# A change to a kernel

A Trainium2 kernel in raw Bass. Each change is traced through the code before it is run; then its result is given, and at the end why.

## The inputs

From the reference program:

~~~python
D_MODEL = 1024
BATCH = 1
SEQ = 2048
DEPTH = 1
GRID_W = 64
CTX_LEN = 256
D_MIX = D_MODEL
D_CONF = D_MIX // 4
D_SC = D_MIX // 4
GLA_HEADS = 4
GLA_DK = D_MIX // 4 // GLA_HEADS
GLA_DV = D_MIX // 2 // GLA_HEADS
GLA_RANK = 16
GLA_TAU = 16.0
GLA_CHUNK = 32
CONF_K = 31
SC_K = 3
N_EXPERTS = 16
EC_FACTOR = 2
D_EXPERT = D_MODEL
EPS = 1e-6
CONF_IN = 2 * D_CONF
GLA_QK = GLA_HEADS * GLA_DK
GLA_V = GLA_HEADS * GLA_DV
SC_IN = 3 * D_SC
OFF_Q = CONF_IN
OFF_K = OFF_Q + GLA_QK
OFF_V = OFF_K + GLA_QK
OFF_AF = OFF_V + GLA_V
OFF_AB = OFF_AF + GLA_RANK
OFF_R = OFF_AB + GLA_RANK
OFF_SC = OFF_R + GLA_V
D_IN = OFF_SC + SC_IN
SPLITS = [OFF_Q, OFF_K, OFF_V, OFF_AF, OFF_AB, OFF_R, OFF_SC]
kernel_name = 'hybrid_conformer_gla_shortconv_ec_moe_dit'
_drawn_inputs = setup_inputs
def setup_inputs(seed: int = 0) -> dict:
    key = jax.random.key(seed)
    ks = jax.random.split(key, 32)
    f32 = jnp.float32
    nrm = lambda k, shape, scale: jax.random.normal(k, shape, f32) * scale
    L = DEPTH
    return {
        'x': nrm(ks[0], (BATCH, SEQ, D_MODEL), 1.0),
        'c': nrm(ks[1], (BATCH, D_MODEL), 1.0),
        'ctx': nrm(ks[2], (BATCH, CTX_LEN, D_MODEL), 1.0),
        'c_ctx': nrm(ks[3], (D_MODEL,), 1.0),
        'ada_w': nrm(ks[4], (L, D_MODEL, 6 * D_MODEL), 0.5 * D_MODEL ** -0.5),
        'ada_b': nrm(ks[5], (L, 6 * D_MODEL), 0.02),
        'norm1_w': 1.0 + nrm(ks[6], (L, D_MODEL), 0.02),
        'norm2_w': 1.0 + nrm(ks[7], (L, D_MODEL), 0.02),
        'w_in': nrm(ks[8], (L, D_MODEL, D_IN), D_MODEL ** -0.5),
        'conf_dw_w': nrm(ks[9], (L, CONF_K, D_CONF), CONF_K ** -0.5),
        'conf_dw_b': nrm(ks[10], (L, D_CONF), 0.02),
        'conf_ln_w': 1.0 + nrm(ks[11], (L, D_CONF), 0.02),
        'conf_ln_b': nrm(ks[12], (L, D_CONF), 0.02),
        'gla_wa_f': nrm(ks[13], (L, GLA_RANK, GLA_QK), GLA_RANK ** -0.5),
        'gla_ba_f': nrm(ks[14], (L, GLA_QK), 0.02),
        'gla_wa_b': nrm(ks[15], (L, GLA_RANK, GLA_QK), GLA_RANK ** -0.5),
        'gla_ba_b': nrm(ks[16], (L, GLA_QK), 0.02),
        'gla_gn_w': 1.0 + nrm(ks[17], (L, GLA_V), 0.02),
        'sc_w': nrm(ks[18], (L, SC_K, D_SC), SC_K ** -0.5),
        'sc_b': nrm(ks[19], (L, D_SC), 0.02),
        'w_out': nrm(ks[20], (L, D_MIX, D_MODEL), D_MIX ** -0.5),
        'router_w': nrm(ks[21], (L, D_MODEL, N_EXPERTS), D_MODEL ** -0.5),
        'exp_w1': nrm(ks[22], (L, N_EXPERTS, D_MODEL, D_EXPERT), D_MODEL ** -0.5),
        'exp_w3': nrm(ks[23], (L, N_EXPERTS, D_MODEL, D_EXPERT), D_MODEL ** -0.5),
        'exp_w2': nrm(ks[24], (L, N_EXPERTS, D_EXPERT, D_MODEL), D_EXPERT ** -0.5),
        'final_norm_w': 1.0 + nrm(ks[25], (D_MODEL,), 0.02),
    }
def setup_inputs(seed=0):
    import zlib
    import numpy as np
    out = dict(_drawn_inputs(seed))
    spreads = {}
    factors = {'ctx': 6.679,
     'c_ctx': 8.0,
     'norm1_w': 6.098,
     'norm2_w': 23.129,
     'conf_dw_b': 64.0,
     'conf_ln_w': 200.0,
     'conf_ln_b': 200.0,
     'gla_wa_f': 3.759,
     'gla_ba_f': 64.0,
     'gla_wa_b': 2.969,
     'gla_ba_b': 64.0,
     'gla_gn_w': 64.0,
     'sc_b': 64.0,
     'final_norm_w': 22.204}
    for name, (base, spread) in spreads.items():
        noise = np.random.default_rng([zlib.crc32(name.encode()), seed]).standard_normal(out[name].shape)
        drawn = base * np.exp(spread * noise) if base else spread * noise
        out[name] = __import__('jax').numpy.asarray(drawn.astype(out[name].dtype))
    for name, factor in factors.items():
        out[name] = (out[name] * factor).astype(out[name].dtype)
    return out
~~~

## The kernel

This version passes the check below. Parts that the changes do not touch are left out, as marked.

~~~python
import math
from contextlib import ExitStack
import concourse.bass as bass
from concourse import mybir
F32 = mybir.dt.float32
F32R = mybir.dt.float32r
BF16 = mybir.dt.bfloat16
F16 = mybir.dt.float16
I32 = mybir.dt.int32
U32 = mybir.dt.uint32
ALU = mybir.AluOpType
ACT = mybir.ActivationFunctionType
AX = mybir.AxisListType
P = 128
D = 1024
KD = D // P
# ... lines 17 to 35 left out
CAP = 256
# ... lines 37 to 40 left out
def mm3(nc, out, w_hi, w_lo, x_hi, x_lo, start, stop):
    nc.tensor.matmul(out, w_hi, x_hi, start=start, stop=False)
    nc.tensor.matmul(out, w_hi, x_lo, start=False, stop=False)
    return nc.tensor.matmul(out, w_lo, x_hi, start=False, stop=stop)
# ... lines 45 to 47 left out
    def sb(name, shape, dt=F32):
        return stack.enter_context(nc.sbuf_tensor(name, shape, dt))
# ... lines 50 to 66 left out
def phase_project(nc, v, sem, block, low, top, tail):
# ... lines 68 to 88 left out
    def area(n):
        return (slice(0, LC), 0, LC) if n == 4 else (slice(n * NB, (n + 1) * NB), LC + n * NB, NB)
# ... lines 91 to 136 left out
        turned_by.append((turned_by[-1] if u else KD) + sum(len(k_steps[u, k]) for k in range(KD)))
    F, B = slice(0, DK), slice(DK, P)
    taps = [CONF_K // 2] + [t for t in range(CONF_K) if t != CONF_K // 2]
    g_tiles, a_tiles = ([i for i, (_, kind) in enumerate(tiles) if kind == k] for k in "ga")
    conv_start = [first[a_tiles[0]] + 5, first[a_tiles[1]] + 5]
    conv_stop = [first[g_tiles[1]] + 1, LAST - 3]
    NPAIR = L // P + 2
    NSTEP = L // P
    with ExitStack() as st:
        sb, _ = alloc(nc, st)
        zbuf, acc = sb("zbuf", [P, L]), sb("acc", [P, L])
        zone = nc.sbuf_base
        kd, qd, vt = sb("kd", [P, NB]), sb("qd", [P, NB]), sb("vt", [P, NB])
        ke, bs, dm, q1, kc, q4, kp = (sb(n, [P, NB]) for n in ("ke", "bs", "dm", "q1", "kc", "q4", "kp"))
        ktok, vtok, ust = (sb(n, [P, 4, P]) for n in ("ktok", "vtok", "ust"))
        pt, ost = sb("pt", [P, 4, P]), sb("ost", [P, NB])
        wab, af = sb("wab", [P, 2, P]), sb("af", [P, NB])
        begin, m_up = sb("begin", [P, NB], BF16), sb("m_up", [P, P])
        lnq = sb("lnq", [P, 1])
        mg, gsum = sb("mg", [P, 2, NB // CH]), sb("gsum", [P, NB // P])
        fac_k, fac_q = sb("fac_k", [P, NB // P, 2]), sb("fac_q", [P, NB // P, 2])
# ... lines 158 to 165 stand in the diff
        def at(name, shape, offset, dt=F32):
            return nc.alloc_sbuf_tensor_at(name, shape, dt, offset=offset)
        AREA = KD * NB * 4
        adaw = [at(f"adaw{i}", [P, KD, 256], low + int(off * AREA)) for i, off in enumerate((2, 2.5, 6, 6.5, 3, 3.5))]
        mrow, junk = at("mrow", [P, 2, 256], low + 7 * AREA), at("junk", [P, D], low + 7 * AREA + AREA // 2)
        swide, pick2 = at("swide", [P, KD, 32], low + AREA), at("pick2", [P, 2], low + AREA + KD * P)
        wraw2 = at("wraw2", [P, KD, P], low + AREA + 2 * KD * P)
        xb = [at(f"xb{i}", [P, D], zone + i * D * 4) for i in range(NX)]
        hf = [at(f"hf{i}", [P, 2 * P], zone + NX * D * 4 + i * D) for i in range(4)]
        madd = [at("madd", [P, D], zone + NX * D * 4), xb[5]]
        spare = zone + (NX + 1) * D * 4
        wa_hi, wa_lo = (at(f"wa_{n}", [P, KD, 32], spare + i * D, F32R) for i, n in enumerate(("hi", "lo")))
        m16, a16, m8, a8 = (at(n, [16, P], spare + i * P * 4) for i, n in enumerate(("m16", "a16", "m8", "a8")))
        m8, a8 = m8[0:8, :], a8[0:8, :]
        raw_rows = v.aff[:, :, :].rearrange("p t e -> p (t e)")
        crow, vrow = raw_rows[0:2 * KD, 0:P], raw_rows[:, P:2 * P]
        n8, mcol = raw_rows[0:8, 0:P], raw_rows[:, P:P + 24]
        small = v.pair_decay[:, :, :].rearrange("p h c -> p (h c)")
        st1, st2 = small[:, 0:16], small[:, 16:32]
        modt = small[:, 32:64].rearrange("p (s j) -> p s j", s=2)
# ... lines 186 to 188 left out
        S = {n: sem("b_" + n) for n in (
            "w_loaded", "w_hi_ready", "w_lo_ready", "multiplied", "act_read", "gate_ready", "z_ready", "tap_added",
# ... lines 191 to 209 left out
      "k_read": (S["k_read"], NJ), "o_read": (S["o_read"], 4 * HEADS),
# ... lines 211 to 233 left out
        def weights_of(i):
            return (wa_hi, wa_lo) if i == 0 else (whi[(i - 1) % 2], wlo[(i - 1) % 2])
# ... lines 236 to 246 left out
        vectors = [
# ... lines 248 to 259 left out
            (vrow[R_AB:R_AB + 16, :], by_row(v.ada_b[0, 0:2 * D])),
# ... lines 261 to 268 left out
        def _(sp):
# ... lines 270 to 275 left out
            def gate_weights(h):
                if h >= 2:
                    sp.wait_ge(S["logits_ready"], 5 * (h - 1))
                for f, (wa, ba) in enumerate(((v.gla_wa_f, v.gla_ba_f), (v.gla_wa_b, v.gla_ba_b))):
                    d = slice(f * DK, (f + 1) * DK)
# ... lines 281 to 331 left out
            def piece(d):
# ... lines 333 to 337 left out
                sp.dma_start(xb[d % 5][:, :], v.ada_w[0, k * P:(k + 1) * P, (2 + j) * D:(3 + j) * D]
# ... lines 339 to 372 left out
            for tile, src in ((a16[:, :], v.ada_b[0, 2 * D:4 * D]), (a8, v.ada_b[0, 4 * D:5 * D]), (n8, v.norm2_w[0])):
                sp.dma_start(tile, by_row(src)).then_inc(S["rows_loaded"], 16)
            for u in range(NSLOT):
# ... lines 376 to 384 left out
                if u == 23:
                    sp.wait_ge(S["rows_ready"], 2)
                    sp.dma_start(by_row(v.modrows[0:2 * D]), m16[:, :]).then_inc(S["rows_stored"], 16)
                    sp.dma_start(by_row(v.modrows[2 * D:3 * D]), m8).then_inc(S["rows_stored"], 16)
# ... lines 389 to 443 left out
        def _(act):
            def split(i):
# ... lines 446 to 449 left out
                nc.scalar.activation(weights_of(i)[0][:, :, 0:m], raw_of(i)[:, :, 0:m], ACT.Copy).then_inc(S["w_hi_ready"], 1)
            def evict(u):
# ... lines 452 to 457 left out
                if kind == "g":
                    wait(act, "tap_added", CONF_K * g_tiles.index(i))
                    nc.scalar.activation(zbuf[:, n * NB:(n + 1) * NB], src, ACT.Copy).then_inc(S["act_read"], 1)
# ... lines 461 to 467 left out
                nc.scalar.activation(stage[slot_of[u]][0:m, 0:w], src,
                                     ACT.Silu if kind == "r" else ACT.Copy).then_inc(S["act_read"], 1)
# ... lines 470 to 479 left out
            def value_rows(j):
# ... lines 481 to 484 left out
                nc.scalar.activation(vtok[:, 0:np_, :], bvk[:, 0:np_ * P], ACT.Copy).then_inc(S["v_read"], 1)
            def exps(j):
# ... lines 487 to 494 left out
                for fac, half, to in ((fac_k, F, 0), (fac_k, B, 1), (fac_q, F, 1), (fac_q, B, 0)):
                    nc.scalar.activation(fac[half, 0:np_, to:to + 1], end[half, :, 1 - to:2 - to], ACT.Exp, scale=1.0 / TAU)
# ... lines 497 to 510 left out
            def key_rows(j):
# ... lines 512 to 514 left out
                nc.scalar.activation(ktok[:, 0:np_, :], bvk[:, 0:np_ * P], ACT.Copy).then_inc(S["k_read"], 1)
            def early_scores(j):
# ... lines 517 to 519 left out
                nc.scalar.activation(pt[:, :, :], bsf[:, :].rearrange("p (j i) -> p j i", i=P), ACT.Copy
                                     ).then_inc(S["early_copied"], 1)
            def update(j):
# ... lines 523 to 525 left out
                nc.scalar.activation(ust[B, 0:np_, :], bu[B, 0:np_ * P], ACT.Copy).then_inc(S["u_read"], 1)
            def outputs(j):
# ... lines 528 to 530 left out
                nc.scalar.activation(ost[:, :], bsf[:, :], ACT.Copy).then_inc(S["o_read"], 1)
# ... lines 532 to 536 left out
            def root(g):
                c = slice(2 * g, 2 * g + 2)
                act.wait_ge(S["squares_ready"], 2 * g + 2)
                nc.scalar.activation(msq[:, c], ssq[:, c], ACT.Ln, bias=v.epsc[:, :], scale=1.0 / D
# ... lines 541 to 543 left out
            def normal(i):
                act.wait_ge(S["roots_ready"], i // 2 + 1)
                nc.scalar.activation(xb[i % NX][:, :], xb[i % NX][:, :], ACT.Copy, scale=rst[:, i:i + 1]
# ... lines 547 to 607 left out
        def _(dve):
            def split(i):
                m = width(i)
                dve.wait_ge(S["w_hi_ready"], i + 1)
                hi, lo = weights_of(i)
                nc.vector.tensor_tensor(lo[:, :, 0:m], raw_of(i)[:, :, 0:m], hi[:, :, 0:m],
                                        ALU.subtract).then_inc(S["w_lo_ready"], 1)
# ... lines 615 to 656 left out
            def decays(j):
# ... lines 658 to 660 left out
                nc.vector.scalar_tensor_tensor(ke[:, 0:w], zb[:, 0:w], 0.0, ke[:, 0:w], ALU.min, ALU.subtract
# ... lines 662 to 671 left out
                for half, mid, end in ((F, CH // 2 - 1, CH - 1), (B, CH // 2, 0)):
                    nc.vector.tensor_copy(mg[half, 0, 0:nch], b3[half, :, mid:mid + 1].rearrange("p c o -> p (c o)"))
                    last = nc.vector.tensor_copy(mg[half, 1, 0:nch], b3[half, :, end:end + 1].rearrange("p c o -> p (c o)"))
                last.then_inc(S["head_products"], 1)
                wait_products(dve, j, "marks")
                nc.vector.tensor_tensor(ch3(ke[:, 0:w]), b3, mg[:, 1, 0:nch].unsqueeze(2).to_broadcast([P, nch, CH]),
                                        ALU.subtract).then_inc(S["head_products"], 1)
                end2 = mg[:, 1, 0:nch].rearrange("p (a e) -> p a e", e=2)
                nc.vector.tensor_tensor(gsum[:, 0:np_], end2[:, :, 0], end2[:, :, 1], ALU.add).then_inc(S["head_products"], 1)
                if lat(j):
                    nc.vector.tensor_tensor(ch3(dm[:, :]), b3, mg[:, 0, :].unsqueeze(2).to_broadcast([P, NB // CH, CH]),
                                            ALU.subtract).then_inc(S["head_products"], 1)
# ... lines 684 to 747 left out
            def split_rows(n):
# ... lines 749 to 754 left out
                nc.vector.tensor_tensor(lo, hf[n % 4][:, :], hi, ALU.subtract).then_inc(S["h_lo_ready"], 1)
# ... lines 756 to 825 left out
        def _(pe):
            def ada(b):
                pe.wait_ge(ada_loaded[b % 6], 16 * (b // 6 + 1))
                wait(pe, "ada_read", b - 2)
                for half in range(2):
                    for g in range(4):
                        rows = slice(32 * g, 32 * g + 32)
                        last = nc.tensor.matmul(bank[b % 3][rows, 0:256], swide[:, 2 * g + half, :],
                                                adaw[b % 6][:, 2 * g + half, :], start=(half == 0), stop=(half == 1))
# ... lines 835 to 857 left out
            def unit(u):
# ... lines 859 to 870 left out
                for k in range(KD):
                    if u < NEARLY and i == 0:
                        pe.wait_ge(S["h_lo_ready"], k + 1 + (0 if n == 4 else KD * (2 * n + 2)))
                    last = mm3(nc, bank[u % NBANK][0:m, 0:w], w_hi[:, k, 0:m], w_lo[:, k, 0:m],
# ... lines 875 to 892 left out
            def scores(j):
# ... lines 894 to 899 left out
                for t in range(4):
                    o = slice(t * P, (t + 1) * P)
                    for early, (half, bk) in enumerate(((F, bsf), (B, bsb))):
                        for e in (0, 1):
                            nc.tensor.matmul(halves(bk[:, o])[:, :, e, :], (kc if e == early else dm)[half, o],
                                             halves(q1[half, o])[:, :, e, :], start=True, stop=True)
                for t in range(4):
                    for early, (half, bk) in enumerate(((F, bsf), (B, bsb))):
                        key, query = (t * P + (0, CH)[early], t * P + (CH, 0)[early])
                        last = nc.tensor.matmul(bk[half, query:query + CH], ke[half, key:key + CH],
                                                bs[half, query:query + CH], start=True, stop=True)
# ... lines 911 to 968 left out
def tail_stage(nc, v, sem, low, high):
    NBK, TILES = L // NB, NB // P
    HALF = D // 2
    NQ = 2 * NT
    def cols(t):
        return slice((t % TILES) * P, (t % TILES + 1) * P)
    def place(start):
        at = [start]
        def take(name, shape, dt=F32):
            tile = nc.alloc_sbuf_tensor_at(name, shape, dt, offset=at[0])
            at[0] += -(-math.prod(shape[1:]) * 4 // 32) * 32
            return tile
        return take, at
    if True:
        AREA = KD * NB * 4
        def area(n, part):
            return place(low + (4 * part + n) * AREA)[0]
        cat = [area(0, i)(f"cat{i}", [P, KD, NB]) for i in range(2)]
        take = area(0, 1)
        sr_first, scu_first = [take(f"srf{i}", [P, NB]) for i in range(2)], take("scuf", [P, 3, NB + 2])
        wo_hi, wo_lo = ([area(1 + i, part)(f"{n}{i}", [P, 4, D], F32R) for i in range(2)]
# ... lines 990 to 997 stand in the diff
        qp = [take(f"qp{i}", [P, NB]) for i in range(2)]
        sq, rs = [take(f"sq{i}", [P, NB]) for i in range(2)], [take(f"rs{i}", [P, NB]) for i in range(2)]
        ones = take("ones", [P, P])
        sr = [take(f"sr{i}", [P, NB]) for i in range(2)]
        v.rows_at = at[0]
        xt, h2 = [take(f"xt{i}", [P, D]) for i in range(2)], [take(f"h2{i}", [P, D]) for i in range(2)]
        v.short_at = at[0]
        scu = take("scu", [P, 3, NB + 2])
        rw, sel = take("rw", [P, KD, 32]), take("sel", [P, NE])
        pieces = take("pieces", [P, P])
        ssq, lns, rst = (take("o_" + n, [P, NT]) for n in ("ssq", "lns", "rst"))
        nmax, esum, erec = (take("o_" + n, [P, NT]) for n in ("nmax", "esum", "erec"))
        assert at[0] <= nc.sbuf_usable_end
        def gates_of(i):
            return (sr_first if i < HEADS else sr)[i % 2]
        def short_of(m):
            return scu_first if m < 2 else scu
        by, (bt, bl, bm, bi, bn) = v.bank[0:3], v.bank[3:8]
        S = {n: sem("d_" + n) for n in (
            "ones_set", "conv_loaded", "query_loaded0", "query_loaded1", "query_ahead0", "query_ahead1", "gate_loaded0", "gate_loaded1", "short_loaded",
            "w_loaded0", "w_loaded1", "w_hi_ready", "w_lo_ready",
# ... lines 1019 to 1097 left out
        def sync_body(sp):
            done(sp, "multiplied", "rows_stored")
            block_in(sp, 1)
            sp.dma_start(mb[:, :, :], v.modrows.rearrange("(j n) -> j n", n=D).partition_broadcast(P)
# ... lines 1102 to 1221 left out
        def tensor_body(pe):
            def multiply(q):
                t, half = divmod(q, 2)
                if half == 0:
                    pe.wait_ge(S["cat_lo_ready"], t + 1)
                wait(pe, "y_read", q - 2)
                c = slice(half * HALF, (half + 1) * HALF)
                for k in range(KD):
                    if t == 0:
                        pe.wait_ge(S["w_lo_ready"], k + 1)
                    last = mm3(nc, by[q % 3][:, :], ct_hi[t % 2][:, k, :], ct_lo[t % 2][:, k, :],
# ... lines 1233 to 1293 left out
        def w_high(act, k):
            act.wait_ge(S[f"w_loaded{k // 4}"], 16)
            nc.scalar.activation(wo_hi[k // 4][:, k % 4, :], raw[k // 4][:, k % 4, :], ACT.Copy).then_inc(S["w_hi_ready"], 1)
# ... lines 1297 to 1352 left out
        def scalar_body(act):
            def cat_hi(t):
# ... lines 1355 to 1360 left out
                nc.scalar.activation(ct_hi[t % 2][:, :, :], cat[t // TILES % 2][:, :, cols(t)], ACT.Copy
                                     ).then_inc(S["cat_hi_ready"], 1)
            def row_root(t):
                c = slice(t, t + 1)
# ... lines 1365 to 1368 left out
                nc.scalar.activation(lns[:, c], ssq[:, c], ACT.Ln, bias=v.epsc[:, :], scale=1.0 / D
# ... lines 1370 to 1372 left out
            def turned(t, b):
# ... lines 1374 to 1376 left out
                nc.scalar.activation(h2t[:, 4 * b:4 * b + 4, :], (bi if apart else bt)[:, :].rearrange(
                    "p (k c) -> p k c", c=P), ACT.Copy).then_inc(S["turn_read"], 1)
            def copy_pieces(t):
                act.wait_ge(S["pieces_ready"], t + 1)
                wait(act, "logits_ready", t)
                nc.scalar.activation(pieces[:, :], bl[:, P:2 * P], ACT.Copy).then_inc(S["pieces_read"], 1)
# ... lines 1383 to 1410 left out
        def w_low(dve, k):
            dve.wait_ge(S["w_hi_ready"], k + 1)
            nc.vector.tensor_tensor(wo_lo[k // 4][:, k % 4, :], raw[k // 4][:, k % 4, :], wo_hi[k // 4][:, k % 4, :],
                                    ALU.subtract).then_inc(S["w_lo_ready"], 1)
# ... lines 1415 to 1499 left out
        def vector_body(dve):
            def cat_lo(t):
                dve.wait_ge(S["cat_hi_ready"], t + 1)
                nc.vector.tensor_tensor(ct_lo[t % 2][:, :, :], cat[t // TILES % 2][:, :, cols(t)], ct_hi[t % 2][:, :, :],
                                        ALU.subtract).then_inc(S["cat_lo_ready"], 1)
            def result(q):
                t, half = divmod(q, 2)
                c = slice(half * HALF, (half + 1) * HALF)
# ... lines 1508 to 1510 left out
                if half == 0 and t >= 2:
# ... lines 1512 to 1516 left out
                if half == 0:
# ... lines 1518 to 1568 left out
def route_stage(nc, v, sem, low, high):
    SUB = 16
    GE = 8
# ... lines 1572 to 1578 left out
        def take(name, shape, dt=F32, size=4):
            tile = nc.alloc_sbuf_tensor_at(name, shape, dt, offset=at[0])
            at[0] += -(-math.prod(shape[1:]) * size // 32) * 32
            return tile
        return take, at
    if True:
        AREA = KD * NB * 4
        take, at = place(high)
        adaw = [take(f"r_adaw{i}", [P, KD, 256]) for i in range(4)]
        silu_c, bias2 = take("silu_c", [P, KD, P]), take("bias2", [P, D])
        pick, lanes = take("pick", [P, SUB, P], F16, 2), take("lanes", [P, SUB, P], F16, 2)
        apart, apart8 = take("apart", [P, P], I32), take("apart8", [P, P], I32)
        same, same8 = take("same", [P, P], BF16, 2), take("same8", [P, P])
        onesb, before, far = (take(n, [P, P], BF16, 2) for n in ("onesb", "before", "far"))
        begin = take("r_begin", [P, NE, NT], BF16, 2)
        steps16, steps_high = take("steps16", [P, SUB, GE], F16, 2), take("steps_high", [P, SUB, GE], F16, 2)
        token = take("token", [P, NT])
        steps_of, quarter = take("steps_of", [P, ROUNDS + 1, 4], I32), take("quarter", [P, 4], I32)
        row, row8, row16 = take("row", [P, 1], I32), take("row8", [P, 1], I32), take("row16", [P, 1])
        base, cand, inc, step = take("base", [P, 4], I32), take("cand", [P, 4], I32), take("inc", [P, 1]), take("step", [P, 1], I32)
        part_count, got = take("part_count", [P, 3], BF16, 2), take("got", [P, 3])
        assert at[0] <= v.rows_at
# ... lines 1601 to 1612 stand in the diff
        S = {n: sem("r_" + n) for n in (
            "apart_ready", "row_ready", "quarter_ready", "steps_made", "mask8_ready", "scan_set", "steps_set", "lanes_ready",
            "before_ready", "far_ready", "same_ready",
            "aff_turned", "aff_stored", "silu_ready", "bias_loaded", "parts_counted", "counts_summed", "thr_spread", "thr_turned",
            "masks_ready", "scans_ready", "above_ranked", "ties_ranked", "above_read", "hot_low_ready", "low_weighted",
            "tokens_placed", "hot_high_ready", "blocks_ready", "found_ready", "list_ready", "gate_ready",
            "pick_far", "pick_ready", "dve_link")}
        ada_loaded = [sem(f"r_ada{i}") for i in range(4)]
        v.aff_stored = S["aff_stored"]
        v.hot_free = (S["blocks_ready"], 1)
        def by_half(ap):
            return ap.rearrange("p t (g e) -> p (t g) e", e=GE)
        def ranked(bank):
            return bank[:, 0:NT * NE].rearrange("p (e t) -> p e t", t=NT)
        def gate_loads(sp):
            for i in range(4):
                o = 5 * D + i * 256
                sp.dma_start(adaw[i][:, :, :], v.ada_w[0, :, o:o + 256].rearrange("(k p) n -> p k n", p=P)
                             ).then_inc(ada_loaded[i], 16)
            sp.dma_start(bias2[:, :], v.ada_b[0, 5 * D:].partition_broadcast(P)).then_inc(S["bias_loaded"], 16)
# ... lines 1633 to 1653 left out
        def tables(pool):
            pool.iota(steps16[:, :, :], pattern=[[1, SUB], [0, GE]], base=0, channel_multiplier=0,
                      allow_small_or_imprecise_dtypes=True).then_inc(S["steps_set"], 1)
            pool.iota(steps_high[:, :, :], pattern=[[SUB, SUB], [0, GE]], base=int(HALF_WAY) - FAR, channel_multiplier=0,
# ... lines 1658 to 1660 left out
            pool.iota(lanes[:, :, :], pattern=[[-1, SUB], [1, P]], base=0, channel_multiplier=0,
                      allow_small_or_imprecise_dtypes=True).then_inc(S["lanes_ready"], 1)
        def wide_silu(act):
            nc.scalar.activation(silu_c[:, :, :], v.scol[:, :, 0:1].to_broadcast([P, KD, P]), ACT.Copy
                                 ).then_inc(S["silu_ready"], 1)
            nc.scalar.activation(far[:, :], v.ident[:, :], ACT.Copy, scale=float(-FAR)).then_inc(S["far_ready"], 1)
        def same_masks(dve):
            dve.wait_ge(S["apart_ready"], 1)
            nc.vector.tensor_scalar(apart8[:, :], apart[:, :], GE - 1, None, ALU.bitwise_and).then_inc(S["mask8_ready"], 1)
# ... lines 1670 to 1690 left out
        def emit(block):
            @block.tensor
            def _(pe):
# ... lines 1694 to 1736 left out
                for s in range(2):
                    r = slice(s * 64, s * 64 + 64)
                    for b in range(SUB):
                        last = nc.tensor.matmul((btok, bcnt)[s][:, 0:NE].rearrange("p (g e) -> p g e", e=GE),
                                                pick[r, b, :], found[r, :, b, :],
                                                start=(b == 0), stop=(b == SUB - 1))
                last.then_inc(S["list_ready"], 1)
            @block.scalar
            def _(act):
# ... lines 1746 to 1753 left out
                nc.scalar.activation(slot_above[:, :, :], ranked(babove), ACT.Copy).then_inc(S["above_read"], 1)
                act.wait_ge(S["steps_set"], 3)
                for t in range(TD, NT):
                    if t == TD or t % 4 == 0:
                        act.wait_ge(S["hot_low_ready"], t // 4 + 1)
                    nc.scalar.activation(hot_token[:, 2 * t:2 * t + 2, :, :], hot_low[:, 2 * t:2 * t + 2, :, :], ACT.Copy,
                                         scale=token[:, t:t + 1]).then_inc(S["tokens_placed"], 1)
            @block.vector
            def _(dve):
# ... lines 1763 to 1771 left out
                for i in range(ROUNDS):
# ... lines 1773 to 1781 left out
                    link(nc.vector.scalar_tensor_tensor(got[:, :], bcnt[:, 0:3], CAP - 0.5,
# ... lines 1783 to 1806 left out
                link(nc.vector.tensor_scalar(high16[:, :, :], token_major, HALF_WAY - (SUB - 1) / 2, None, ALU.add))
                link(nc.vector.scalar_tensor_tensor(low16[:, :, :], token_major, HALF_WAY, high16[:, :, :],
                                                    ALU.add, ALU.subtract))
                def one_hot(out, which, steps, h):
                    size = [P, h.stop - h.start, SUB, GE]
# ... lines 1812 to 1814 left out
                for t in range(0, NT, 4):
                    one_hot(hot_low, low16, steps16, slice(2 * t, 2 * t + 8)).then_inc(S["hot_low_ready"], 1)
# ... lines 1817 to 1821 left out
                for t in range(0, NT, 4):
                    one_hot(hot_high, high16, steps_high, slice(2 * t, 2 * t + 8)).then_inc(S["hot_high_ready"], 1)
                dve.wait_ge(S["blocks_ready"], 1)
                nc.vector.tensor_tensor(found[:, :, :, :].rearrange("p g b e -> p g (b e)"),
# ... lines 1826 to 1830 left out
                def gate_rows(i):
                    c = slice(i * 512, (i + 1) * 512)
# ... lines 1833 to 1844 left out
        route.wide_silu, route.same_masks, route.turn_weights, route.gate, route.emit = (
            wide_silu, same_masks, turn_weights, gate, emit)
        return route
RAW_ORDER = [(0, 0), (1, 0), (0, 1), (1, 1), (2, 0), (2, 1)]
def load_expert(sp, v, e, key):
    m, a = key
    one = bass.ds(e, 1)
    if m < 2:
        w = (v.exp_w1, v.exp_w3)[m]
        src = w[0, one, :, a * 512:(a + 1) * 512].rearrange("o (k p) n -> p (o k) n", p=P)
    else:
        src = v.exp_w2[0, one, a * 512:(a + 1) * 512, :].rearrange("o (k p) n -> p (o k) n", p=P)
    sp.dma_start(v.raw[key][:, :, :], src).then_inc(v.s_raw[key], 16)
def phase_experts(nc, v, sem, block, start):
    NI, NR = 24, 4
    FD = KD
    with ExitStack() as st:
        _, ps = alloc(nc, st)
        at = [start]
        def sb(name, shape, dt=F32):
            tile = nc.alloc_sbuf_tensor_at(name, shape, dt, offset=at[0])
# ... lines 1866 to 1878 stand in the diff
        pause = sb("epause", [P, 2])
        gates = [sb(f"gates{i}", [P, NE]) for i in range(2)]
        fw, junk = sb("fw", [P, D]), sb("fjunk", [P, D])
        ssq, msq, rst, nt = (sb("f_" + n, [P, NT + 2]) for n in ("ssq", "msq", "rst", "nt"))
        spare = [sb(f"spare{i}", [P, D]) for i in range(3)]
        gidx = v.gidx
        sidx = [sb(f"sidx{i}", [P, 1], U32) for i in range(2)]
        bh = [ps(f"bh{i}", [P, 512]) for i in range(2)]
        bt = [ps(f"ebt{i}", [P, 512]) for i in range(2)]
        by = [ps(f"eby{i}", [P, 512]) for i in range(4)]
        S = {n: sem("e_" + n) for n in (
            "w_hi_ready", "w_lo_ready", "item_multiplied", "silu_ready", "hidden_ready", "hidden_hi_ready",
            "hidden_lo_ready", "turned", "x_hi_ready", "x_lo_ready", "y_ready", "gathered0", "gathered1",
            "scattered0", "scattered1", "scatter_over", "gates_loaded0", "gates_loaded1", "scatter_index_ready",
            "pause_set", "carried", "weight_loaded", "squares_ready", "row_ready", "rows_stored", "sum_ready",
            "row_log_ready", "row_root_ready", "last_summed", "picked_ready", "picked_stored", "dve_link")}
        S["gather_index_ready"] = v.s_gather_index
        rows_loaded = [sem(f"e_rows{g}") for g in range(5)]
        ROW_GROUPS = ((0, 3), (3, 7), (7, 11), (11, 15), (15, 16))
        last_item = {(0, 0): 6, (1, 0): 7, (0, 1): 14, (1, 1): 15, (2, 0): 19, (2, 1): 23}
        def wait(eng, s, value):
            if not isinstance(value, int) or value > 0:
                eng.wait_ge(s, value)
        def item_slot(n):
            return (n % 2, n // 2 // 4) if n < 16 else (2, (n - 16) // 4)
# ... lines 1904 to 1912 stand in the diff
            g = group(t)
            if g == 0:
                return spare[t][:, :]
            i = t - ROW_GROUPS[g][0]
            return raw[RAW_ORDER[g - 1]][:, 2 * i:2 * i + 2, :].rearrange("p a b -> p (a b)")
        def loop(eng, body):
            body(0, True, False)
            with eng.Fori(1, NE - 1) as e:
                body(e, False, False)
            body(NE - 1, False, True)
        if True:
            @block.sync
            def _(sp):
                with sp.Fori(1, NE) as e:
                    for key in RAW_ORDER:
                        sp.wait_ge(S["w_lo_ready"], e * NI - (NI - 1 - last_item[key]))
                        load_expert(sp, v, e, key)
                sp.dma_start(fw[:, :], v.final_norm_w.partition_broadcast(P)).then_inc(S["weight_loaded"], 16)
                sp.wait_ge(S["scatter_over"], NE - 1)
                for g, (first, end) in enumerate(ROW_GROUPS):
                    if g:
# ... lines 1934 to 1986 left out
                    pool.indirect_dma_start(out=xs[s][:, :], out_offset=None, in_=v.x2d,
                                            in_offset=bass.IndirectOffsetOnAxis(ap=gidx[s][:, :], axis=0)
                                            ).then_inc(S[f"gathered{s}"], 16)
                pool.wait_ge(S["rows_stored"], 16 * NT)
                for s in range(2):
                    pool.wait_ge(S["picked_ready"], s + 1)
                    pool.indirect_dma_start(out=v.out0[0], out_offset=bass.IndirectOffsetOnAxis(ap=gidx[s][:, :], axis=0),
                                            in_=yo[s][:, :], in_offset=None).then_inc(S["picked_stored"], 16)
                pool.wait_ge(S["picked_stored"], 32)
            @block.tensor
            def _(pe):
                def turn(e, j):
                    s, k0 = j // 2, 4 * (j % 2)
                    pe.wait_ge(S[f"gathered{s}"], e * 16 + 16)
                    if j >= 2:
                        pe.wait_ge(S["x_lo_ready"], e * 4 + (j - 1))
                    for k in range(4):
                        last = nc.tensor.transpose(bt[j % 2][:, k * P:(k + 1) * P],
                                                   xs[s][:, (k0 + k) * P:(k0 + k + 1) * P], v.ident[:, :])
                    last.then_inc(S["turned"], 1)
# ... lines 2007 to 2013 stand in the diff
                        wait(pe, S["hidden_ready"], e * FD + (f - 1))
                        for m in range(2):
# ... lines 2016 to 2023 stand in the diff
                        turn(e + 1, 0)
                        turn(e + 1, 1)
                    for f in range(FD - NR if last_e else FD):
                        if f == 2 and not last_e:
                            turn(e + 1, 2)
                            turn(e + 1, 3)
                        n = 16 + f
                        pe.wait_ge(S["w_lo_ready"], e * NI + (n + 1))
                        pe.wait_ge(S["hidden_lo_ready"], e * FD + (f + 1))
                        if f == 0:
                            wait(pe, S["y_ready"], e * 4)
                        for s in range(2):
                            for half in range(2):
                                last = down(f, s, half)
                        last.then_inc(S["item_multiplied"], 1)
                    if last_e:
                        for s in range(2):
                            for f in range(FD - NR, FD):
                                if s == 0:
                                    pe.wait_ge(S["w_lo_ready"], e * NI + 16 + f + 1)
                                    pe.wait_ge(S["hidden_lo_ready"], e * FD + (f + 1))
                                for half in range(2):
                                    last = down(f, s, half)
                            last.then_inc(S["last_summed"], 1)
                for j in range(4):
                    turn(0, j)
                loop(pe, body)
            @block.scalar
            def _(act):
                def split(e, n):
                    key = item_slot(n)
# ... lines 2055 to 2061 stand in the diff
                def hid_hi(e, f):
                    act.wait_ge(S["hidden_ready"], e * FD + (f + 1))
                    nc.scalar.activation(ht_hi[:, f, :], hft[f % 2][:, :], ACT.Copy).then_inc(S["hidden_hi_ready"], 1)
                def tok_hi(e, j):
                    s, k0 = j // 2, 4 * (j % 2)
                    act.wait_ge(S["turned"], e * 4 + (j + 1))
                    nc.scalar.activation(xt_hi[:, k0:k0 + 4, s * P:(s + 1) * P],
                                         bt[j % 2][:, :].rearrange("p (k c) -> p k c", c=P), ACT.Copy
                                         ).then_inc(S["x_hi_ready"], 1)
                def squares(first, end):
                    for t in range(first, end):
                        first_t, end_t = ROW_GROUPS[group(t)]
                        act.wait_ge(rows_loaded[group(t)], 16 * (end_t - first_t))
                        wait(act, S["squares_ready"], t)
                        nc.scalar.activation(junk[:, :], rows(t), ACT.Square, accum_out=ssq[:, t:t + 1]
                                             ).then_inc(S["squares_ready"], 1)
                def root(first, end):
                    c = slice(first, end)
                    act.wait_ge(S["squares_ready"], end)
                    nc.scalar.activation(msq[:, c], ssq[:, c], ACT.Ln, bias=v.epsc[:, :], scale=1.0 / D
                                         ).then_inc(S["row_log_ready"], 1)
# ... lines 2083 to 2086 left out
                def body(e, first, last):
                    for f in range(FD + 1):
                        if not (first and f < NR // 2):
# ... lines 2090 to 2113 left out
                        for j in range(0, 4, 2):
                            tok_hi(e + 1, j)
                            tok_hi(e + 1, j + 1)
                            split(e, 18 + j)
                            split(e, 19 + j)
                        split(e, 22)
                        split(e, 23)
                act.wait_ge(*v.hot_free)
                for n in range(NR):
                    split(0, n)
                for j in range(4):
                    tok_hi(0, j)
                loop(act, body)
                for s in range(2):
                    act.wait_ge(S["sum_ready"], s + 1)
                    act.wait_ge(S["squares_ready"], NT + s)
                    nc.scalar.activation(junk[:, :], yo[s][:, :], ACT.Square, accum_out=ssq[:, NT + s:NT + s + 1]
                                         ).then_inc(S["squares_ready"], 1)
                    root(NT + s, NT + s + 1)
            @block.vector
            def _(dve):
# ... lines 2135 to 2141 stand in the diff
                    nc.vector.tensor_tensor(hft[f % 2][:, :], sil[f % 2][:, :], bh[f % 2][:, CAP:2 * CAP], ALU.mult
                                            ).then_inc(S["hidden_ready"], 1)
                def hid_lo(e, f):
                    dve.wait_ge(S["hidden_hi_ready"], e * FD + (f + 1))
                    nc.vector.tensor_tensor(ht_lo[:, f, :], hft[f % 2][:, :], ht_hi[:, f, :], ALU.subtract
                                            ).then_inc(S["hidden_lo_ready"], 1)
                def tok_lo(e, j):
                    s, k0 = j // 2, 4 * (j % 2)
                    dve.wait_ge(S["x_hi_ready"], e * 4 + (j + 1))
                    nc.vector.tensor_tensor(xt_lo[:, k0:k0 + 4, s * P:(s + 1) * P],
                                            bt[j % 2][:, :].rearrange("p (k c) -> p k c", c=P),
                                            xt_hi[:, k0:k0 + 4, s * P:(s + 1) * P], ALU.subtract).then_inc(S["x_lo_ready"], 1)
                def index(dst, e, s, signal):
                    nc.vector.tensor_scalar(dst[s][:, :], v.tok[:, :, s][:, bass.ds(e, 1)], 0.0, None, ALU.add
                                            ).then_inc(signal, 1)
                def roots(first, end):
                    c = slice(first, end)
                    dve.wait_ge(S["squares_ready"], end)
                    link(nc.vector.tensor_scalar(msq[:, c], ssq[:, c], 1.0 / D, EPS, ALU.mult, ALU.add))
                    rsqrt(nc, link, rst[:, c], msq[:, c], nt[:, c])
                def normal(first, end):
# ... lines 2163 to 2169 left out
                def picked(s):
# ... lines 2171 to 2174 left out
                    for half in range(2):
                        w = slice(half * 512, (half + 1) * 512)
                        nc.vector.scalar_tensor_tensor(yo[s][:, w], by[2 * s + half][:, :],
# ... lines 2178 to 2185 left out
                def result(e, s):
# ... lines 2187 to 2189 left out
                    for half in range(2):
                        w = slice(half * 512, (half + 1) * 512)
                        nc.vector.scalar_tensor_tensor(yo[s][:, w], by[2 * s + half][:, :],
                                                       gates[s][:, bass.ds(e, 1)], v.gate2[:, w],
                                                       ALU.mult, ALU.mult).then_inc(S["y_ready"], 1)
                def body(e, first, last):
# ... lines 2196 to 2198 left out
                    for f in range(FD + 1):
                        if not (first and f < NR // 2):
# ... lines 2201 to 2244 left out
                for n in range(NR):
# ... lines 2246 to 2249 left out
def trunk_kernel(nc, v):
    in_use = []
    v.prep, v.intra, v.upd, v.modrows = (nc.dram_tensor(n, shape, F32, kind="Internal").ap() for n, shape in (
        ("prep", (HEADS, P, L)), ("intra", (HEADS, P, L)), ("upd", (HEADS, P, L // P + 2, DV)), ("modrows", (3 * D,))))
# ... lines 2254 to 2257 left out
    with ExitStack() as keep:
        sb, ps = alloc(nc, keep)
# ... lines 2260 to 2268 left out
        with nc.Block() as block:
            with ExitStack() as hst:
# ... lines 2271 to 2287 left out
                v.gate2 = nc.alloc_sbuf_tensor_at("gate2", [P, D], F32, offset=low)
                v.raw = {(m, a): nc.alloc_sbuf_tensor_at(f"raw{m}{a}", [P, KD, 512] if m < 2 else [P, 4, D], F32,
                                                         offset=low + D * 4 + i * KD * 512 * 4)
# ... lines 2291 to 2295 left out
            phase_experts(nc, v, sem, block, low + D * 4 + len(RAW_ORDER) * KD * 512 * 4)
# ... lines 2297 to 2300 left out
_SCRATCH = {'mods': (2, 5 * D), 'uT': (D_IN, LT), 'accT': (2 * P, L), 'oT': (HEADS * DV, L), 'h2d': (L, D), 'x2d': (L, D)}
# ... lines 2302 to 2322 left out
~~~

## The check

Each version is built for the chip and then run in the instruction-level simulator with its race detector on. The run must end, and the outputs must be finite and agree with the reference within bounds. A version can fail by a data race, a semaphore race, a deadlock, NaN or inf, wrong values, a read of memory that it has not written, or a refusal by the build. The simulator fills memory that was never written with NaN and refuses most reads of bytes that still belong to an earlier tile.

## Change 1, to the kernel above

~~~diff
--- before.py
+++ after.py
@@ -158,8 +158,8 @@
         one = sb("one", [P, 1])
         wraw = sb("wraw", [P, KD, P])
         gap = sb("gap", [P, 8])
-        whi = [sb(f"whi{i}", [P, KD, P], F32R) for i in range(2)]
-        wlo = [sb(f"wlo{i}", [P, KD, P], F32R) for i in range(2)]
+        wpair = [sb(f"wpair{i}", [P, KD, P, 2], F32R) for i in range(2)]
+        whi, wlo = ([w[:, :, :, half] for w in wpair] for half in range(2))
         stage = [sb(f"stage{i}", [P, NB]) for i in range(NS)]
         v.state = [nc.alloc_sbuf_tensor_at(f"state{g}", [P, NPAIR, DV], F32, offset=top + g * NPAIR * DV * 4)
                    for g in range(HEADS)]
@@ -990,8 +990,8 @@
                         for part, n in enumerate(("wo_hi", "wo_lo")))
         raw = [area(1 + i, 1)(f"wo_raw{i}", [P, 4, D]) for i in range(2)]
         take = area(3, 0)
-        ct_hi = [take(f"ct_hi{i}", [P, KD, P], F32R) for i in range(2)]
-        ct_lo = [take(f"ct_lo{i}", [P, KD, P], F32R) for i in range(2)]
+        ctpair = [take(f"ctpair{i}", [P, KD, P, 2], F32R) for i in range(2)]
+        ct_hi, ct_lo = ([c[:, :, :, half] for c in ctpair] for half in range(2))
         take = area(3, 1)
         mb, h2t = take("mb", [P, 3, D]), take("h2t", [P, KD, P])
         take, at = place(high + HEADS * (L // P + 2) * DV * 4)
@@ -1601,12 +1601,12 @@
         take, at = place(v.short_at)
         afft, over, thr_wide = take("afft", [P, 2 * P]), take("over", [P, 3, 2 * P], BF16, 2), take("thr_wide", [P, P])
         above, eq, cum_above, cum_eq = (take(n, [P, NE, NT], BF16, 2) for n in ("above", "eq", "cum_above", "cum_eq"))
+        found = take("found", [P, 2, SUB, GE], F16, 2)
         assert at[0] <= v.short_at + 3 * (NB + 2) * 4
         take, at = place(low + 6 * AREA + 4096 * 1)
         hot_high, hot_low, hot_token = (take(n, [P, 2 * NT, SUB, GE], F16, 2) for n in ("hot_high", "hot_low", "hot_token"))
         slot_above, slot = take("slot_above", [P, NE, NT]), take("slot", [P, NE, NT])
         high16, low16 = take("high16", [P, NT, NE], F16, 2), take("low16", [P, NT, NE], F16, 2)
-        found = take("found", [P, 2, SUB, GE], F16, 2)
         assert at[0] <= high
         bgate = [v.bank[5], v.bank[7]]
         bcnt, babove, bthr, beq, btok, bfound = (v.bank[i] for i in (0, 1, 2, 3, 4, 6))
@@ -1866,13 +1866,13 @@
             at[0] += -(-math.prod(shape[1:]) * 4 // 32) * 32
             return tile
         raw, raw_loaded = v.raw, v.s_raw
-        shi = [sb(f"shi{i}", [P, D], F32R) for i in range(NR)]
-        slo = [sb(f"slo{i}", [P, D], F32R) for i in range(NR)]
+        split_w = [sb(f"split_w{i}", [P, 2 * D], F32R) for i in range(NR)]
         xs = [sb(f"xs{i}", [P, D]) for i in range(2)]
         at[0] += 32
         xt_hi, xt_lo = sb("xt_hi", [P, KD, CAP], F32R), sb("xt_lo", [P, KD, CAP], F32R)
         at[0] += 224
-        ht_hi, ht_lo = sb("ht_hi", [P, FD, CAP], F32R), sb("ht_lo", [P, FD, CAP], F32R)
+        htpair = sb("htpair", [P, FD, CAP, 2], F32R)
+        ht_hi, ht_lo = (htpair[:, :, :, half] for half in range(2))
         sil = [sb(f"sil{i}", [P, CAP]) for i in range(2)]
         hft = [sb(f"hft{i}", [P, CAP]) for i in range(2)]
         yo = [sb(f"yo{i}", [P, D]) for i in range(2)]
@@ -1904,9 +1904,11 @@
         def item_src(n):
             t = raw[item_slot(n)]
             return t[:, :, (n // 2 % 4) * P:(n // 2 % 4 + 1) * P] if n < 16 else t[:, (n - 16) % 4, :]
-        def item_dst(buf, n):
-            ap = buf[n % NR][:, :]
-            return ap.rearrange("p (k c) -> p k c", k=KD) if n < 16 else ap
+        def item_dst(half, n):
+            buf = split_w[n % NR]
+            if n < 16:
+                return buf[:, :].rearrange("p (k c x) -> p k c x", k=KD, x=2)[:, :, :, half]
+            return buf[:, half * D:(half + 1) * D]
         def group(t):
             return next(g for g, (first, end) in enumerate(ROW_GROUPS) if first <= t < end)
         def rows(t):
@@ -2007,7 +2009,7 @@
                 def down(f, s, half):
                     c, w, n = slice(s * P, (s + 1) * P), slice(half * 512, (half + 1) * 512), 16 + f
                     return mm3(nc, by[2 * s + half][:, :], ht_hi[:, f, c], ht_lo[:, f, c],
-                               shi[n % NR][:, w], slo[n % NR][:, w], start=(f == 0), stop=(f == FD - 1))
+                               item_dst(0, n)[:, w], item_dst(1, n)[:, w], start=(f == 0), stop=(f == FD - 1))
                 def body(e, first, last_e):
                     pe.wait_ge(S["x_lo_ready"], e * 4 + 4)
                     for f in range(FD):
@@ -2016,8 +2018,7 @@
                             n = 2 * f + m
                             pe.wait_ge(S["w_lo_ready"], e * NI + (n + 1))
                             for k in range(KD):
-                                c = slice(k * P, (k + 1) * P)
-                                last = mm3(nc, bh[f % 2][:, m * CAP:(m + 1) * CAP], shi[n % NR][:, c], slo[n % NR][:, c],
+                                last = mm3(nc, bh[f % 2][:, m * CAP:(m + 1) * CAP], item_dst(0, n)[:, k, :], item_dst(1, n)[:, k, :],
                                            xt_hi[:, k, :], xt_lo[:, k, :], start=(k == 0), stop=(k == KD - 1))
                             last.then_inc(S["item_multiplied"], 1)
                     if not last_e:
@@ -2055,7 +2056,7 @@
                     if n in (0, 1, 8, 9, 16, 20):
                         act.wait_ge(raw_loaded[key], e * 16 + 16)
                     wait(act, S["item_multiplied"], e * NI + (n - NR + 1))
-                    nc.scalar.activation(item_dst(shi, n), item_src(n), ACT.Copy).then_inc(S["w_hi_ready"], 1)
+                    nc.scalar.activation(item_dst(0, n), item_src(n), ACT.Copy).then_inc(S["w_hi_ready"], 1)
                 def silu(e, f):
                     act.wait_ge(S["item_multiplied"], e * NI + (2 * f + 2))
                     nc.scalar.activation(sil[f % 2][:, :], bh[f % 2][:, 0:CAP], ACT.Silu).then_inc(S["silu_ready"], 1)
@@ -2135,7 +2136,7 @@
                 link = linker(dve, S["dve_link"])
                 def split(e, n):
                     dve.wait_ge(S["w_hi_ready"], e * NI + (n + 1))
-                    nc.vector.tensor_tensor(item_dst(slo, n), item_src(n), item_dst(shi, n), ALU.subtract
+                    nc.vector.tensor_tensor(item_dst(1, n), item_src(n), item_dst(0, n), ALU.subtract
                                             ).then_inc(S["w_lo_ready"], 1)
                 def hid(e, f):
                     dve.wait_ge(S["silu_ready"], e * FD + (f + 1))
~~~

### Trace

1. The hunks in order.
   - Project: `whi`/`wlo`, four [P, KD, P] F32R tiles, become two `wpair` tiles [P, KD, P, 2] with hi and lo as step-2 views.
   - Tail: `ct_hi`/`ct_lo` become views of `ctpair` in `area(3, 0)`.
   - Route: `found` moves from the hot area to the area at `v.short_at`.
   - Experts: `shi`/`slo` become four `split_w` tiles [P, 2*D], and `ht_hi`/`ht_lo` become views of `htpair`.
   - `item_dst` now takes a half. It gives interleaved views for n < 16 and two contiguous halves for n >= 16.
   - `down`, the up-projection `mm3`, the ACT `split` and the DVE `split` use the new `item_dst`.
   - No semaphore changes.

2. Python and shapes. `([w[:, :, :, half] for w in wpair] for half in range(2))` is unpacked at once. Each inner list is built while `half` holds its own value, so `whi` is the half-0 views and `wlo` the half-1 views. The ACT and DVE `split` then slice the views of `weights_of` as `[:, :, 0:m]`. Slicing a view is already done with `v.tok[:, :, s][:, bass.ds(e, 1)]`, and an integer last index with `end2[:, :, 0]`. In `item_dst`, 2*D = 2048 = 8*128*2, so the rearrange gives [P, 8, 128, 2] and the half is [P, 8, 128]. `item_dst(0, n)[:, k, :]` is [P, 128], as lhsT needs. For n >= 16, `[:, w]` is a contiguous [P, 512] moving operand.

3. Operand legality. Every interleaved view that reaches TensorE is a stationary one: `w_hi[:, k, 0:m]`, `ct_hi[t % 2][:, k, :]`, `ht_hi[:, f, c]`, `item_dst(0, n)[:, k, :]`. Dim 0 remains the partition and the later step is two elements, in line with the Trainium skill's SBUF page, where later dims are element steps along the partition. Starts are multiples of 4 bytes. The Trainium skill does not say that an fp32r stationary operand must have step 1. The writers (ACT Copy, DVE subtract) still write F32R outputs, with at most two free dims.

4. Space. `wpair` is 2 x 8192 where there were 4 x 4096. `ctpair` is the same, 16384 bytes, all of one AREA. `split_w` is 4 x 8192 = 32768, as before, and `htpair` is 8*256*2*4 = 16384, as before. Later offsets do not move.
   For `found` at `short_at`: `afft` 1024, `over` 1536, `thr_wide` 512 and four masks of 512 make 5120. `found` is 2*16*8*2 = 512, giving 5632, against an assert limit of 3*514*4 = 6168. It holds with 536 bytes to spare.

5. Slot reuse in `split_w`. Does the layout switch at n = 16 overwrite unread data? Item 16 takes `split_w[0]`, last used by item 12. Its hi half covers both hi and lo bytes of item 12. ACT has waited for `item_multiplied` >= e*24 + 13, which item 12's last matmul raises after reading both halves. Item 0 of expert 1 waits for 24 - 3 = 21, the signal of item 20. In the middle, item 9 waits for 6, item 5's signal. DVE writes lo only after `w_hi_ready` >= e*24 + n + 1, and PE reads after `w_lo_ready`. A slot is freed whole each time, so the halves changing place is harmless.

6. `htpair`. `hid_hi` at (e+1, f) needs `hidden_ready`, which through `silu_ready` needs `item_multiplied` of (e+1) items 2f and 2f+1. PE issues these after all of expert e's `down` calls, and matmuls complete in program order. Both halves of chunk f are free then; chunks do not overlap one another.

7. `ctpair` and `wpair`. Pair t % 2 holds precisely hi and lo of one t, and both are read by the same `multiply`. The wait lines of `cat_hi` are left out, but a wait that frees `ct_hi[t % 2]` frees the matmuls that read `ct_lo` too: each k does hi·hi, hi·lo, lo·hi, so a completion signal at the end of t covers all. The first write now spreads over a wider span of area 3 by ACT; the older readers there belong to the projection, whose last banks ACT evicted. `wpair` follows the same pattern per tile.

8. Now the first expert items against the route stage. `start` is low + 4096 + 6*16384 = low + 102400, which is also `low + 6 * AREA + 4096`, the base of `hot_high`. Relative to it: `hot_high` 0–8192, `hot_low` to 16384, `hot_token` to 24576, `slot_above` to 25600, `slot` to 26624, `high16` and `low16` to 27648. The old `found` was at 27648–28160.
   Formerly ACT's first four writes covered 0–16384 and DVE's covered the rest. Now ACT's hi writes for n = 0..3 spread over 0–32768, gated by `act.wait_ge(*v.hot_free)`, i.e. `blocks_ready` >= 1. Is anything in 16384–32768 alive after `blocks_ready`?

9. `hot_token`, `slot_above`, `slot`, `high16`, `low16`: DVE builds the one-hots from `low16` and `high16` before the last `hot_high_ready`, and the block matmuls consume these before `blocks_ready`. ACT's own `tokens_placed` writes precede. The exact PE lines (1694–1736) are left out; DVE's read of the product comes after `blocks_ready`, which fits. `found` would have been alive: DVE writes it after `dve.wait_ge(S["blocks_ready"], 1)` and PE reads it up to `list_ready`. The move takes exactly it out of ACT's reach.

10. Bytes 28672–32768 of the block are low + 131072–135168. If `high` is low + 8*AREA, that is the first half of `r_adaw0`, read by the gate matmuls. Could ACT overwrite it before they finish? Formerly DVE wrote there, after `gate_rows`. Now the order needs the gate matmuls to be issued on PE before the one that raises `blocks_ready`. The call of `gate` is left out. It is exported as `route.gate` along with `wide_silu`, `same_masks` and `turn_weights`, which prepare inputs ahead of the `emit` body. A gate issued there precedes `blocks_ready` on the in-order PE. This is the one order not closed by a printed line.

11. New home of `found`. In the short area it follows `cum_eq`, and no other route tile overlaps it. Its bytes also belong to `scu`'s third row, of which `cum_eq` already takes the neighbouring part earlier. Among expert tiles, taking the same `high`, `short_at` is low + 201216, so `found` is at low + 206336. Expert offset 103936 falls in `spare[2]` (103200–107296). `spare` is the home of group-0 rows, loaded after `sp.wait_ge(S["scatter_over"], NE - 1)`, long after `list_ready`. That closes it.

12. Weighing. Values are unchanged, since only addresses move. No wait count changes, so no deadlock or semaphore race arises. Riskiest is ACT's wider first write over the hot area, closed by `act.wait_ge(*v.hot_free)` together with the move of `found`. The remaining doubts are a race on `r_adaw0` should the gate be issued late, and a build rule on strided fp32r weights, neither shown by a printed line. The forecast is a pass, with a data race the next candidate.

Verdict before the run: it passes the check (chance of passing: 74 in 100).

### Result

The version passed the check. It also gave the right result on a Trainium2 chip.

## Why change 1 passed

A near version failed with a data race:

~~~text
RaceCondition: Single-core race (core 0)
WRITE(split_w3_11160) without proper synchronization with prior op WRITE(found_8111) which is DVE instruction #1156, but this WRITE is only synchronized with DVE instructions through #1155.
Prior Instruction I-11146 : DVE TensorTensor wait:S[r_blocks_ready]>=1 out=[dt.float16@found_8111_set:[[256, 128], [1, 256]]] in=[dt.float32@bank6_set:[[512, 128], [1, 256]], dt.float32@same8_8078_set:[[128, 128], [0, 2], [1, 128]]] op=AluOpType.mult  update:S[r_found_ready]++1
[cut]
~~~

From that version to this one:

~~~diff
--- before.py
+++ after.py
@@ -1602,4 +1602,5 @@
         afft, over, thr_wide = take("afft", [P, 2 * P]), take("over", [P, 3, 2 * P], BF16, 2), take("thr_wide", [P, P])
         above, eq, cum_above, cum_eq = (take(n, [P, NE, NT], BF16, 2) for n in ("above", "eq", "cum_above", "cum_eq"))
+        found = take("found", [P, 2, SUB, GE], F16, 2)
         assert at[0] <= v.short_at + 3 * (NB + 2) * 4
         take, at = place(low + 6 * AREA + 4096 * 1)
@@ -1607,5 +1608,4 @@
         slot_above, slot = take("slot_above", [P, NE, NT]), take("slot", [P, NE, NT])
         high16, low16 = take("high16", [P, NT, NE], F16, 2), take("low16", [P, NT, NE], F16, 2)
-        found = take("found", [P, 2, SUB, GE], F16, 2)
         assert at[0] <= high
         bgate = [v.bank[5], v.bank[7]]
~~~

`found` is the weak place. The expert tiles start at low + 102400, the base of `hot_high`. The old `found` lay 27648 to 28160 bytes above it, inside the new `split_w[3]` (24576 to 32768).

`item_dst(0, n)` interleaves hi and lo for `n < 16`, so ACT's first split into that slot crosses those bytes. Besides the loads of the raw weights, ACT waits there only on `act.wait_ge(*v.hot_free)`, that is `blocks_ready` >= 1. DVE writes `found` after the same count, so the wait cannot cover that write.

The near version's message says so: the write of `split_w3` is ordered with DVE only through #1155, while #1156, waiting on `S[r_blocks_ready]>=1`, writes `found`. The message as printed does not name the later instruction; likely it is ACT's split of item 3.

The two versions differ only in where `found = take(...)` stands. Placed after `cum_eq`, it ends at 5632 of 6168 bytes and, if `high` is low + 8 * AREA, overlaps in the expert stage only `spare[2]`, loaded after `sp.wait_ge(S["scatter_over"], NE - 1)`.

Before the change the old bytes of `found` belonged in the expert stage to `slo[2]`, which DVE itself wrote, so ACT's splits did not touch them. The rule, from code and message: a wait orders only what precedes its increment.

The trace in hindsight. Steps 8, 9 and 11 decided it: the wider ACT write, `found` alive past `blocks_ready`, and its new home. One sentence is false: step 10 calls its order the one not closed by a printed line, though the waits of `cat_hi` in step 7 and the block matmuls in step 9 were not printed either. The sums recount: 5632 against 6168, `found` formerly at 27648 to 28160, `spare[2]` at 103200 to 107296. Steps 7, 9 and 10 rested on left-out lines: the waits of `cat_hi`, the block matmuls, and the value of `high` with the call of `gate`. Step 11 took the same value of `high`. The pass settles for the checker the doubts about a race on `r_adaw0` and about strided fp32r weights; the correct chip run shows such weights run there too.

To carry over. When a tile's layout is changed so that another engine writes bytes it did not write before, list every earlier tile at those addresses and check that the new writer's wait follows that tile's last write and read, not just an earlier signal of the same stage.
